# A change to a kernel

A Trainium2 kernel in raw Bass for eight cores. Each change is traced through the code before it is run; then its result is given, and at the end why.

## The inputs

From the reference program:

~~~python
D_MODEL = 2048
BATCH = 8
SEQ = 2048
DEPTH = 2
N_A_LAYERS = DEPTH // 2
N_B_LAYERS = DEPTH - N_A_LAYERS
NH_A = 8
DK_A = D_MODEL // 2 // NH_A
DV_A = D_MODEL // NH_A
QK_A = NH_A * DK_A
V_A = NH_A * DV_A
CONV_A = 4
CHUNK = 64
A_IN_COLS = 2 * QK_A + 3 * V_A + 2 * NH_A
NH_B = 16
DH_B = 128
W_B = NH_B * DH_B
QBLOCK = 128
ALPHA = (2.0 * DEPTH) ** 0.25
BETA = (8.0 * DEPTH) ** -0.25
LN_EPS = 1e-5
kernel_name = "yoco_mlstm_stickbreaking_hybrid"
def setup_inputs(seed: int = 0) -> dict:
    key = jax.random.key(seed)
    ks = jax.random.split(key, 16)
    f32 = jnp.float32
    nrm = lambda k, shape: jax.random.normal(k, shape, f32)
    x = nrm(ks[0], (BATCH, SEQ, D_MODEL))
    a_w_in = nrm(ks[1], (N_A_LAYERS, D_MODEL, A_IN_COLS)) * D_MODEL ** -0.5
    i_bias = 0.1 * nrm(ks[2], (N_A_LAYERS, NH_A))
    f_bias = jnp.linspace(3.0, 6.0, NH_A, dtype=f32)[None, :] + 0.1 * nrm(ks[3], (N_A_LAYERS, NH_A))
    a_gate_b = jnp.concatenate([i_bias, f_bias], axis=-1)
    a_conv_w = nrm(ks[4], (N_A_LAYERS, CONV_A, 2 * QK_A)) * CONV_A ** -0.5
    a_conv_b = 0.01 * nrm(ks[5], (N_A_LAYERS, 2 * QK_A))
    a_head_g = 1.0 + 0.02 * nrm(ks[6], (N_A_LAYERS, V_A))
    a_w_out = nrm(ks[7], (N_A_LAYERS, V_A, D_MODEL)) * (V_A ** -0.5) * BETA
    a_ln_g = 1.0 + 0.02 * nrm(ks[8], (N_A_LAYERS, D_MODEL))
    a_ln_b = 0.02 * nrm(ks[9], (N_A_LAYERS, D_MODEL))
    kv_w = nrm(ks[10], (D_MODEL, 2 * W_B)) * D_MODEL ** -0.5
    b_w_in = nrm(ks[11], (N_B_LAYERS, D_MODEL, 2 * W_B)) * D_MODEL ** -0.5
    b_w_out = nrm(ks[12], (N_B_LAYERS, W_B, D_MODEL)) * (W_B ** -0.5) * BETA
    b_ln_g = 1.0 + 0.02 * nrm(ks[13], (N_B_LAYERS, D_MODEL))
    b_ln_b = 0.02 * nrm(ks[14], (N_B_LAYERS, D_MODEL))
    return {"x": x, "a_w_in": a_w_in, "a_gate_b": a_gate_b, "a_conv_w": a_conv_w, "a_conv_b": a_conv_b,
            "a_head_g": a_head_g, "a_w_out": a_w_out, "a_ln_g": a_ln_g, "a_ln_b": a_ln_b,
            "kv_w": kv_w, "b_w_in": b_w_in, "b_w_out": b_w_out, "b_ln_g": b_ln_g, "b_ln_b": b_ln_b}
~~~

## The kernel

This version passes the check below. Parts that the changes do not touch are left out, as marked.

~~~python
import contextlib
import math
import numpy as np
import concourse.bass as bass
import concourse.mybir as mybir
from concourse.bass_utils import run_bass_kernel_spmd
F32 = mybir.dt.float32
BF16 = mybir.dt.bfloat16
AF = mybir.ActivationFunctionType
ALU = mybir.AluOpType
AX = mybir.AxisListType
S = 2048
D = 2048
KC = 16
NT = 16
NH_A = 8
NH_B = 16
NN = NH_A * NT
# ... lines 19 to 22 left out
K = 1024
SCALE = 128.0 ** -0.5
# ... lines 25 to 31 left out
class Plan:
# ... lines 33 to 46 left out
        self.busy, self.ring, self.slots = {}, 0, 19
        self.build()
    def e(self, *a):
        self.ev.append(a)
# ... lines 51 to 56 left out
    def qk_block(self, h, w, tb, first=False):
# ... lines 58 to 66 left out
        self.pend.append(j)
        if tb == 3 and 2 <= h < NH_A - 2:
            self.e("ldqk", h + 2, w)
        yield None
    def flush_silu(self):
        while self.pend:
            j = self.pend.pop(0)
            self.sil.append(j)
            self.e("silu", j)
    def abreast(self, gens):
        for _ in range(4):
            for g in gens:
                next(g)
    def g_tile(self, m, first=False):
        self.gbank.append(self.bank() if first else (1, 7)[m % 2])
        for c in range(0, KC, 4):
            self.e("g", m, c, c + 4)
            if c + 4 < KC:
                yield None
        self.slot[m] = x = min(y for y in range(self.slots) if y not in self.busy)
        self.busy[x] = m
        self.slotof.setdefault(x, []).append(m)
        self.e("gx", m)
        yield None
    def v_tile(self, m, first=False):
        self.vbank.append(self.bank() if first else 2)
        for c in range(0, KC, 8):
            self.e("v", m, c, c + 8)
            if c + 8 < KC:
                yield None
        self.e("vx", m)
        yield None
    def gv_stream(self):
# ... lines 100 to 106 stand in the diff
                    self.e("ldwoa", 2, -1)
    def free_slots(self, low):
        return max((self.slotof[x][-1] for x in self.slotof if x >= low), default=-1) if not any(x >= low for x in self.busy) else None
    def qk_stream(self):
        for h in range(2, NH_A):
            for tb in range(4):
                for w in range(2):
                    yield from self.qk_block(h, w, tb)
        self.e("ldwoa", 3, -1)
    def out_stream(self, X):
        o = self.out[X]
        for t in range(NT):
            self.ldx(X, t)
            self.e("needmid", X, t)
# ... lines 121 to 126 stand in the diff
            self.ldx(X, t + 1)
            for nb in range(4):
                q = 4 * t + nb
                self.ombank[X].append(o["banks"][q % len(o["banks"])])
                for c in range(0, KC, 4):
                    self.e("om", X, q, c, c + 4)
                    if c + 4 < KC:
                        yield None
                was, o["ev"] = o["ev"], q
                if was is not None:
                    self.e("ev", X, was)
                if not o["defer"] or nb == 3:
                    self.e("ev", X, q)
                    o["ev"] = None
                if nb in (1, 2) and o["fin"]:
                    self.finish(X, *o["fin"].pop(0))
                if nb == 2:
                    self.ldx(X, t + 2)
                if nb < 3:
                    yield None
            if X == "A" and self.xtp:
                self.e("xt", self.xtp.pop(0))
            self.e("norm", X, t)
            o["fin"] = [(t, 0), (t, 1)]
            if t == NT - 1:
                for f in o["fin"]:
                    self.finish(X, *f)
            yield None
    def finish(self, X, t, hf):
        i, q = t % 3, self.out[X]["q"]
        self.yst[X][t, hf] = (q, f"{X}y{i}{hf}{q}", self.nth(f"{X}y{i}{hf}{q}"))
        self.e("fin", X, t, hf)
        if X == "A" and hf == 1:
            self.xtp.append(t)
    def ldx(self, X, t):
        o = self.out[X]
        if t >= NT or t <= o["loaded"] or t > o["maxx"]:
# ... lines 164 to 169 left out
    def ld_mid(self, t):
        if t < NT and t > self.midl:
            self.midl = t
            self.e("ldmid", t)
# ... lines 174 to 190 left out
                order = [(0, 0), (0, 1), (0, 2), (1, 0), (1, 1), (1, 2), (0, 3), (1, 3)] + order[8:]
            for k, tb in order:
                j = len(self.pj)
                self.pj.append((h, "KQVZ"[k], tb))
                self.pjbank.append(self.pbank[j % len(self.pbank)])
                for c in range(0, KC, 4):
                    self.e("pj", j, c, c + 4)
                    if c + 4 < KC:
                        yield None
                if tb == 3:
                    self.ldwr(4 * h + k + 4)
                self.e("px", j)
                yield None
                if k == 3 and h == NH_B - 1 and tb < 2:
                    self.e("preload", tb)
                if k == 3 and tb == 3:
                    yield h
    def ldwr(self, u):
        if u < 64:
            self.e("ldwr", u)
    def bpull(self, n):
        for _ in range(n):
            if self.bdone >= NH_B - 1:
                return
            got = next(self.bstream, None)
            if got is not None:
                self.bdone = got
    def build(self):
        e = self.e
        self.out = {X: dict(banks=[1, 2, 3, 7] if X == "A" else [4, 5], ev=None, fin=[], defer=False, loaded=-1,
                            maxx=0 if X == "A" else NT, q="sp") for X in "AB"}
        self.xtp, self.midl = [], -1
        self.gst = {"done": -1, "loaded": 1, "used": -1}
# ... lines 224 to 231 stand in the diff
                e("gif", tb)
                self.flush_silu()
            else:
                e("gif", tb)
                if tb == 3:
                    e("gate1")
                for x, (h, w) in enumerate(heads):
                    for _ in self.qk_block(h, w, tb, True):
                        pass
                    if x:
                        was = self.pend.pop(0)
                        self.sil.append(was)
                        e("silu", was)
                    if tb == 3 and x < 3:
# ... lines 246 to 251 stand in the diff
                e("ldqk", 2, 0)
                e("ldqk", 2, 1)
                e("ldqk", 3, 0)
                e("ldqk", 3, 1)
            tiles = range(4 * tb, 4 * tb + 4)
            if tb == 0:
                self.abreast([self.g_tile(m, True) for m in tiles])
                gens = [self.v_tile(m, True) for m in tiles]
                for _ in range(2):
                    for g in gens:
                        next(g)
            else:
                for m in tiles:
                    for _ in self.g_tile(m, True):
                        pass
                    if m == 13:
                        e("gate5")
# ... lines 269 to 274 stand in the diff
        for i in range(2):
            e("ktr", i)
        e("sc", 0)
        e("kp", 0)
        given = 0
        for n in range(NN + 1):
            want = min(672, (516 * (n + 1)) // 100 if n < 100 else 516 + 6 * (n - 99)) - given
            given += want
            def fill(x):
                for _ in range(x):
                    next(gvs, None)
            if n + 1 < NN:
                e("sc", n + 1)
            if given < 672 or want:
                fill(want // 2)
            else:
                self.opfill("A", 1)
            if n + 1 < NN:
                e("kp", n + 1)
            if n < NN:
                e("st", n)
            if n >= 1:
                e("ob", n - 1)
            if given < 672 or want:
                fill(want - want // 2)
            else:
                self.opfill("A", 4 if n < NN else 3)
            if n >= 1:
                e("oc", n - 1)
            if n < NN:
                e("oa", n)
                del self.busy[self.slot[n]]
            self.flush_silu()
            if n >= 4:
                next(qks, None)
                next(qks, None)
            if n >= NN - 2 and n < NN:
# ... lines 312 to 320 stand in the diff
                    e("ldwoa", nb, self.free_slots(low))
                    self.slots = low
                    del woa[nb]
            if n == 120:
                self.ld_mid(0)
                self.ldx("A", 0)
            if n == 125:
                e("ldln", "A")
        assert not woa and given == 672
        self.bdone, self.bstream = -1, self.proj_stream()
        self.pbank = [4, 5, 1, 2, 3, 6]
        self.out["A"]["banks"] = [1, 2, 3, 7, 6, 4, 5]
        self.out["A"]["maxx"] = NT
        self.ldwr(0)
        self.ldwr(1)
        self.pull("A", 100000)
        self.ldwr(2)
        self.ldwr(3)
        self.bpull(24)
        e("xt", self.xtp.pop(0))
        self.bpull(8)
        self.pbank = [4, 5, 6]
        e("crossinit")
        while self.bdone < 0:
            self.bpull(1)
        last = False
        oB = self.out["B"]
        oB["defer"], oB["q"] = True, "pool"
        for k in range(NUN + 2):
            quota = 0
            if k < NUN:
                h = UNITS[k][0]
                while self.bdone < h:
# ... lines 354 to 370 left out
            elif last:
# ... lines 372 to 420 left out
        oB["defer"], oB["q"] = False, "sp"
# ... lines 422 to 428 left out
silu ACT has a q/k block in QT or KT
# ... lines 430 to 438 left out
gm POOL has an o/z tile's product times the head norm's scale
hg DVE has halved the scale of a head's norm
sc PE has a chunk's scores
stm DVE has a chunk's weighted scores
kp ACT has a chunk's weighted keys
num PE has a chunk's numerators
st PE has a chunk's state update
c32 DVE has the new state
cb ACT has the new state in bf16
oa DVE steps of a chunk's head norm, six each
rs POOL has a chunk's root
mk ACT has a chunk's mixed tile
pj PE has a cross projection block in its bank
pk ACT has moved a K, Q or V block
# ... lines 453 to 476 left out
        self.eng, self.sem, self.seen = eng, sem, {}
    def wait_ge(self, name, v):
        if v > self.seen.get(name, 0):
            self.seen[name] = v
            self.eng.wait_ge(self.sem(name), v)
def build():
# ... lines 483 to 489 left out
    a_g = dt_in("a_g", [NH_A, 128, KC, 512])
    a_v = dt_in("a_v", [NH_A, 128, KC, 256])
# ... lines 492 to 502 left out
    mid_a = nc.dram_tensor("mid_a", [NT, 128, D], BF16).ap()
    mid_b = nc.dram_tensor("mid_b", [4, 128, KC, 512], BF16).ap()
    plan = Plan()
    with contextlib.ExitStack() as es:
        M = es.enter_context(nc.sbuf_tensor("M", [128, 207 * 512], BF16))
# ... lines 508 to 510 left out
        def sem(name):
            if name not in sems:
                sems[name] = es.enter_context(nc.semaphore("s_" + name))
            return sems[name]
        for line in SEMS.split("\n"):
            if line:
                sem(line.split()[0])
        def mv(lo, cols, dt=BF16):
            nb = cols * (2 if dt == BF16 else 4)
            ap = M[:, lo // 2:(lo + nb) // 2]
            return ap if dt == BF16 else ap.bitcast(dt)
        class Bump:
            def __init__(self, lo, hi):
                self.p, self.hi = lo, hi
            def __call__(self, cols, dt=BF16):
                lo = self.p
                self.p += (cols * (2 if dt == BF16 else 4) + 31) // 32 * 32
                assert self.p <= self.hi, (self.p, self.hi)
                return mv(lo, cols, dt)
        def w16(lo, cols):
            return mv(lo, KC * cols).rearrange("p (c n) -> p c n", c=KC)
        al = Bump(205 * K + 640, 207 * K)
        IDB = al(128)
        MASKC = al(128, F32)
        STATS = [al(24, F32) for i in range(2)]
        MV = [al(2, F32) for i in range(2)]
        LS = [al(4, F32) for i in range(2)]
        NH = al(1, F32)
        XTv = mv(0, 4 * KC * 512).rearrange("p (b c j) -> p b c j", b=4, c=KC)
        WAG = [w16((64 + 24 * i) * K, 512) for i in range(2)]
        WAV = [w16((80 + 24 * i) * K, 256) for i in range(2)]
        WQK = [w16((112 + 4 * i) * K, 128) for i in range(4)]
        QT = mv(160 * K, 8 * 512).rearrange("p (b j) -> p b j", b=8)
        KT = mv(168 * K, 8 * 512).rearrange("p (b j) -> p b j", b=8)
        al = Bump(176 * K, 205 * K + 640)
        UB = [al(515, F32) for i in range(2)]
        ACC = [al(512, F32) for i in range(2)]
        VX = [al(VW) for i in range(4)] + [mv(160 * K - 1600 * (i + 1), VW) for i in range(15)]
# ... lines 549 to 556 stand in the diff
        STM = [al(128) for i in range(2)]
        KP = [al(128) for i in range(2)]
        WW = al(128, F32)
        FL = al(128, F32)
        DB = al(128, F32)
        PRT = al(80, F32)
        HALO = al(12, F32).rearrange("p (s k) -> p s k", s=4)
        Z3 = al(4, F32)
        BST = [al(6, F32) for i in range(2)]
        BMV = [al(2, F32) for i in range(2)]
        SS = [al(8, F32) for i in range(2)]
        al = Bump(128 * K, 160 * K - 15 * 1600)
        WGI = al(KC * 16).rearrange("p (c n) -> p c n", c=KC)
        ID32 = al(128, F32)
        ONE32 = al(128, F32)
        GB = al(16, F32)
        GI = al(128, F32)
        SPF = al(128, F32)
        BP = al(128, F32)
        AA = al(128, F32)
        TMP = al(128, F32)
        SMX = al(2, F32)
        ROW = al(512, F32)[0:1, :].rearrange("p (a b) -> p a b", a=4)
        SCN = al(3 * 136, F32)[0:1, :]
        SD0, SD1, SR2 = (SCN[:, 136 * i:136 * (i + 1)] for i in range(3))
# ... lines 582 to 588 stand in the diff
        VVs = [mv(144 * K + 4 * K * i, S).rearrange("p (t n) -> p t n", t=NT) for i in range(2)]
        VT = mv(152 * K, S)
        MS = [mv(156 * K + K * i, 512) for i in range(3)]
        SZ = [mv(80 * K + 2 * K * i, 512, F32) for i in range(NSZ)]
        al = Bump(176 * K, 205 * K + 640)
        U = [al(514, F32) for i in range(NU)]
        P = [al(514, F32) for i in range(NP)]
        A = [al(512) for i in range(6)] + [mv((106 + i) * K, 512) for i in range(4)]
        atl = [(al.p + 31) // 32 * 32, 160 * K, 164 * K]
        AT = [mv(lo, 2048).rearrange("p (j q) -> p j q", j=4) for lo in atl]
        al.p = atl[0] + 4 * K
        ZM = al(514)
        ZZ = al(2)
        WOBL = [64, 68, 72, 76, 90, 94, 98, 102, 120, 124, 144, 152, 112, 116, 168, 172]
        WOB = [mv(lo * K, 4 * 512).rearrange("p (c n) -> p c n", c=4) for lo in WOBL]
        MIDG = [w16(16 * i * K, 512) for i in range(2)]
        SCR = {"A": [[mv(lo, D // 2, F32) for lo in los] for los in
                     ((176 * K, 180 * K), (160 * K, 164 * K), (184 * K + 512, 188 * K + 512))],
               "B": [[mv(lo * K, D // 2, F32) for lo in los] for los in ((48, 52), (56, 60), (128, 136))]}
        LNG = {"A": mv(88 * K, D, F32), "B": mv(32 * K, D, F32)}
        LNB = {"A": mv(96 * K, D, F32), "B": mv(40 * K, D, F32)}
        XB = [mv((104 + 4 * i) * K, D) for i in range(2)]
        def sts(n):
            return n + 1 - (n + 1) // NT
        def kqv(j):
            return sum(kind != "Z" for _, kind, _ in plan.pj[:j + 1])
        def ms_before(z):
            return z // 3 - (z == 63)
        pjord = {p: j for j, p in enumerate(plan.pj)}
        kqvs = [kqv(j) for j in range(len(plan.pj))]
        zs_ = [j + 1 - kqvs[j] for j in range(len(plan.pj))]
        def before(m):
            x = plan.slotof[plan.slot[m]]
# ... lines 622 to 624 left out
        def blk(n):
            h, t = n // NT, n % NT
            return h, t, (4 * h + t // 4) % 8, slice((t % 4) * 128, (t % 4 + 1) * 128), t * 8 + h
        def tensor():
            pe, P_ = Engine(nc.tensor, sem), nc.tensor
            held = {}
            def take(bank, kind, x):
# ... lines 632 to 635 left out
                elif was == "ca":
                    pe.wait_ge("ca", y)
                elif was == "g":
                    pe.wait_ge("ge", y + 1)
                elif was == "v":
                    pe.wait_ge("ve", y + 1)
                elif was == "sc":
                    pe.wait_ge("stm", y + 1)
                elif was == "num":
                    pe.wait_ge("oa", 6 * y + 5)
                elif was == "st":
                    pe.wait_ge("c32", sts(y))
                elif was in ("omA", "omB"):
                    pe.wait_ge(was[2] + "ev", 2 * y + 1)
                elif was == "pj":
# ... lines 651 to 654 left out
                elif was == "fz":
                    pe.wait_ge("us", y + 1)
                elif was == "mix":
                    pe.wait_ge("mx", y + 1)
                elif was == "tp":
# ... lines 660 to 662 left out
            def qk(j, lo, hi):
# ... lines 664 to 666 left out
                if lo == 0:
# ... lines 668 to 670 left out
                for c in range(lo, hi):
# ... lines 672 to 704 left out
            def g(m, lo, hi):
                h, t = m // NT, m % NT
                bank = plan.gbank[m]
                if lo == 0:
# ... lines 709 to 711 left out
                for c in range(lo, hi):
# ... lines 713 to 718 left out
            def v(m, lo, hi):
                h, t = m // NT, m % NT
                bank = plan.vbank[m]
                if lo == 0:
                    take(bank, "v", m)
                    if h:
                        pe.wait_ge(f"d_wav{h % 2}", 16 * ((h + 1) // 2))
                for c in range(lo, hi):
                    if h == 0:
                        pe.wait_ge(f"d_v0{c // 8}", 16)
                    mm = P_.matmul(PS[bank][:, 0:256], lhsT=XTv[:, t // 4, c, (t % 4) * 128:(t % 4 + 1) * 128],
                                   rhs=WAV[h % 2][:, c, :], start=(c == 0), stop=(c == KC - 1))
                if hi == KC:
                    mm.then_inc(sem("vp"), 1)
            def sc(n):
                h, t, b, sl, col = blk(n)
                take(0, "sc", n)
                for w in range(2):
                    pe.wait_ge("silu", silord[plan.qkord[h, w, t // 4]] + 1)
                P_.matmul(PS[0][:, 0:128], lhsT=KT[:, b, sl], rhs=QT[:, b, sl], start=True, stop=True).then_inc(sem("sc"), 1)
            def st(n):
                h, t, b, sl, col = blk(n)
                nb = 4 + n % 2
                take(nb, "num", n)
                pe.wait_ge("stm", n + 1)
                pe.wait_ge("ve", n + 1)
                pe.wait_ge("iv", 2)
                mm = P_.matmul(PS[nb][:, 0:257], lhsT=STM[n % 2], rhs=VX[plan.slot[n]], start=True, stop=(t == 0))
                if t > 0:
                    pe.wait_ge("cb", sts(n - 1))
                    mm = P_.matmul(PS[nb][:, 0:257], lhsT=QT[:, b, sl], rhs=CB, start=False, stop=True)
                mm.then_inc(sem("num"), 1)
                if t < NT - 1:
                    take(6, "st", n)
                    pe.wait_ge("kp", n + 1)
                    P_.matmul(PS[6][:, 0:257], lhsT=KP[n % 2], rhs=VX[plan.slot[n]], start=True, stop=True).then_inc(sem("st"), 1)
            def om(X, q, lo, hi):
                t, nb = q // 4, q % 4
                bank = plan.ombank[X][q]
# ... lines 758 to 764 stand in the diff
                        pe.wait_ge("mx", 60 + t // 4 + 1)
                    else:
# ... lines 767 to 773 stand in the diff
                            pe.wait_ge("d_wob2", 32)
                        if nb == 3:
                            pe.wait_ge("d_wob3", 64)
                        lhsT = MIDG[t // 4 % 2][:, c, (t % 4) * 128:(t % 4 + 1) * 128]
                        rhs = WOB[4 * nb + c // 4][:, c % 4, :]
                    mm = P_.matmul(PS[bank][:, :], lhsT=lhsT, rhs=rhs, start=(c == 0), stop=(c == KC - 1))
                if hi == KC:
                    mm.then_inc(sem(X + "om"), 1)
            def pj(j, lo, hi):
                h, kind, tb = plan.pj[j]
                u = 4 * h + "KQVZ".index(kind)
                bank = plan.pjbank[j]
                if lo == 0:
                    take(bank, "pj", j)
                    pe.wait_ge(f"d_wr{u % 4}", 16 * (u // 4 + 1))
                    for p in range(2):
                        pe.wait_ge(f"d_x1t{p}", 16 * (2 * tb + 2))
                for c in range(lo, hi):
                    mm = P_.matmul(PS[bank][:, :], lhsT=WR[u % 4][:, c, :], rhs=XTv[:, tb, c, :],
                                   start=(c == 0), stop=(c == KC - 1))
                if hi == KC:
                    mm.then_inc(sem("pj"), 1)
            def fz(k, i):
                h, gq, sb = UNITS[k]
                n, w = 4 * k + i, width(k, i)
                take(n % 3, "fz", n)
                pe.wait_ge("pk", kqvs[pjord[h, "Q", gq]])
                pe.wait_ge("pk", kqvs[pjord[h, "K", sb]])
                t0 = gq * 512 + i * 128
                P_.matmul(PS[n % 3][:, 0:w], lhsT=QTs[h % 2][:, t0:t0 + 128],
                          rhs=KTs[h % 2][:, sb * 512:sb * 512 + w], start=True, stop=True).then_inc(sem("zf"), 1)
            tbuf = [PT, PS[6][:, :].bitcast(BF16)]
            def tp(k, pr):
# ... lines 807 to 834 left out
            own = dict(qk=qk, gif=gif, gate2=gate2, gate3=gate3, gate4=gate4, gate5=gate5, g=g, v=v, sc=sc,
                       st=st, om=om, pj=pj, fz=fz, tp=tp, av=av)
# ... lines 837 to 839 left out
        def scalar():
            ac, A_ = Engine(nc.scalar, sem), nc.scalar
            def qkx(j):
# ... lines 843 to 845 left out
                if tb == 0:
                    ac.wait_ge("iv", 5)
                    A_.copy(out=UB[u][:, 0:3], in_=Z3[:, 0:3]).then_inc(sem("u"), 1)
                else:
                    ac.wait_ge("u", ucum[plan.qkord[h, w, tb - 1] + 1])
                    A_.copy(out=UB[u][:, 0:3], in_=HALO[:, hl, :]).then_inc(sem("u"), 1)
                ac.wait_ge("qk", j + 1)
                A_.copy(out=UB[u][:, 3:515], in_=PS[bank][:, :]).then_inc(sem("u"), 1)
                if tb < 3:
                    ac.wait_ge("u", ucum[j] + 1)
                    A_.copy(out=HALO[:, hl, :], in_=PS[bank][:, 509:512]).then_inc(sem("u"), 1)
            def silu(j):
                h, w, tb = plan.qk[j]
                b = (4 * h + tb) % 8
                ac.wait_ge("acc", 4 * (j + 1))
                if h >= 2:
                    ac.wait_ge("num", NT * (h - 2) + 4 * tb + 4)
                A_.activation(out=(QT, KT)[w][:, b, :], in_=ACC[j % 2], func=AF.Silu).then_inc(sem("silu"), 1)
            def gate1():
                ac.wait_ge("cv", 1)
                A_.activation(out=TMP, in_=SPF, func=AF.Exp, scale=-1.0).then_inc(sem("ca"), 1)
                ac.wait_ge("ca", 1)
                A_.activation(out=SPF, in_=TMP, func=AF.Ln, bias=1.0, scale=1.0).then_inc(sem("ca"), 1)
            def gate5():
                ac.wait_ge("cv", 12)
                A_.activation(out=WW, in_=TMP, func=AF.Exp, bias=-0.5 * math.log(128.0), scale=1.0).then_inc(sem("ca"), 1)
                ac.wait_ge("cv", 13)
                A_.activation(out=FL, in_=BP, func=AF.Exp).then_inc(sem("ca"), 1)
                A_.activation(out=DB, in_=PS[7][:, 128:256], func=AF.Exp).then_inc(sem("ca"), 1)
            def gx(m):
                p, x = m % 2, plan.slot[m]
                ac.wait_ge("g", m + 1)
                ac.wait_ge("gt", m - 1)
                ac.wait_ge("oa", 6 * before(m) + 6)
                A_.activation(out=GT[x], in_=PS[plan.gbank[m]][:, 0:256], func=AF.Tanh, scale=0.5)
                A_.activation(out=GZ[p], in_=PS[plan.gbank[m]][:, 256:512], func=AF.Silu).then_inc(sem("ge"), 1)
            def vx(m):
                x, y = plan.slot[m], before(m)
                ac.wait_ge("vp", m + 1)
                if y >= 0 and y % NT < NT - 1:
                    ac.wait_ge("st", sts(y))
                elif y >= 0:
                    ac.wait_ge("num", y + 1)
                A_.copy(out=VX[x][:, 0:256], in_=PS[plan.vbank[m]][:, 0:256]).then_inc(sem("ve"), 1)
# ... lines 890 to 900 stand in the diff
                    ac.wait_ge("c32", sts(n))
                    ac.wait_ge("num", n + 1)
                    ac.wait_ge("ca", 5)
                    A_.activation(out=CB, in_=C32, func=AF.Copy, scale=DB[:, col + 8:col + 9]).then_inc(sem("cb"), 1)
# ... lines 905 to 912 stand in the diff
                for hf in range(2):
                    seg = SCR[X][t % 3][hf]
                    A_.activation(out=seg, in_=seg, func=AF.Identity, bias=LS[p][:, 3:4],
                                  scale=LS[p][:, 1:2]).then_inc(sem(X + "xn"), 1)
            def fin(X, t, hf):
                if X == "A":
                    ac.wait_ge("Afin", 2 * (2 * t + hf) + 2)
                    ac.wait_ge(f"d_x1t{t % 2}", 16 * (t // 2))
                    if t == 0:
                        ac.wait_ge("vp", NN)
                    A_.copy(out=XB[t % 2][:, hf * 1024:(hf + 1) * 1024], in_=SCR[X][t % 3][hf]).then_inc(sem("Axb"), 1)
            def px(j):
                h, kind, tb = plan.pj[j]
                bank = plan.pjbank[j]
                bsl = slice(tb * 512, (tb + 1) * 512)
                ac.wait_ge("pj", j + 1)
                if kind == "Z":
                    z = 4 * h + tb
                    ac.wait_ge("mx", z - NSZ + 1)
                    if z < NSZ:
                        ac.wait_ge("Aom", 64)
                    A_.activation(out=SZ[z % NSZ], in_=PS[bank][:, :], func=AF.Sigmoid).then_inc(sem("sg"), 1)
                elif kind == "V":
                    ac.wait_ge(f"d_vt{tb}", 16 * h)
                    ac.wait_ge("Aom", 64)
                    A_.copy(out=VT[:, bsl], in_=PS[bank][:, :]).then_inc(sem("pk"), 1)
                else:
                    ac.wait_ge("Aom", 64)
                    ac.wait_ge("zf", 40 * (h - 1))
                    A_.copy(out=(KTs if kind == "K" else QTs)[h % 2][:, bsl], in_=PS[bank][:, :]).then_inc(sem("pk"), 1)
            def fz(k, i):
                n, w = 4 * k + i, width(k, i)
                ac.wait_ge("zf", n + 1)
                ac.wait_ge("sn", n - NU + 1)
                A_.activation(out=U[n % NU][:, 512 - w:512], in_=PS[n % 3][:, 0:w], func=AF.Sigmoid,
                              scale=-SCALE).then_inc(sem("us"), 1)
            tbuf = [PT, PS[6][:, :].bitcast(BF16)]
            def tp(k, pr):
# ... lines 951 to 953 left out
                for jj in range(2):
                    j = 2 * pr + jj
                    f0 = j * 128 if sb == gq else 0
                    cp = A_.copy(out=AT[k % NAT][:, j, f0:512], in_=tbuf[pr][:, jj * 512 + f0:(jj + 1) * 512])
# ... lines 958 to 960 left out
            own = dict(qkx=qkx, silu=silu, gate1=gate1, gate5=gate5, gx=gx, vx=vx, kp=kp, st=st, ob=ob, norm=norm,
# ... lines 962 to 965 left out
        def vector():
# ... lines 967 to 977 left out
            def hgs(h):
# ... lines 979 to 994 left out
            def gate1():
# ... lines 996 to 998 left out
                V.tensor_tensor(out=SPF.rearrange("p (t h) -> p t h", h=8), in0=g3[:, :, 8:16],
                                in1=GB[:, 8:16].unsqueeze(1).broadcast_to([128, NT, 8]), op=ALU.add).then_inc(sem("cv"), 1)
                V.tensor_tensor(out=GI.rearrange("p (t h) -> p t h", h=8), in0=g3[:, :, 0:8],
                                in1=GB[:, 0:8].unsqueeze(1).broadcast_to([128, NT, 8]), op=ALU.add).then_inc(sem("cv"), 1)
# ... lines 1003 to 1036 left out
            def sc(n):
                h, t, b, sl, col = blk(n)
                ve.wait_ge("sc", n + 1)
                ve.wait_ge("ca", 3)
                ve.wait_ge("num", n - 1)
                V.scalar_tensor_tensor(out=STM[n % 2], in0=PS[0][:, 0:128], scalar=WW[:, col:col + 1],
                                       in1=MASKC, op0=ALU.mult, op1=ALU.mult).then_inc(sem("stm"), 1)
            def st(n):
                h, t, b, sl, col = blk(n)
                if t == NT - 1:
                    return
                ve.wait_ge("st", sts(n))
                ve.wait_ge("cb", sts(n) - 1)
                if t == 0:
                    V.tensor_copy(out=C32, in_=PS[6][:, 0:257]).then_inc(sem("c32"), 1)
                else:
                    ve.wait_ge("ca", 5)
                    ve.wait_ge("c32", sts(n) - 1)
                    V.scalar_tensor_tensor(out=C32, in0=C32, scalar=DB[:, col:col + 1], in1=PS[6][:, 0:257],
                                           op0=ALU.mult, op1=ALU.add).then_inc(sem("c32"), 1)
            def oa(n):
                h, t, b, sl, col = blk(n)
                p, nb = n % 2, 4 + n % 2
                ss = lambda i: SS[p][:, i:i + 1]
                ve.wait_ge("num", n + 1)
                V.bn_stats(out=BST[p], in_=PS[nb][:, 0:256]).then_inc(sem("oa"), 1)
                ve.wait_ge("cv", 14)
                V.tensor_scalar(out=ss(4), in0=PS[nb][:, 256:257], scalar1=-1.0, scalar2=FL[:, col:col + 1],
                                op0=ALU.mult, op1=ALU.max).then_inc(sem("oa"), 1)
                ve.wait_ge("oa", 6 * n + 2)
                V.tensor_scalar(out=ss(0), in0=PS[nb][:, 256:257], scalar1=ss(4), scalar2=RT_EPS,
                                op0=ALU.max, op1=ALU.mult).then_inc(sem("oa"), 1)
                V.bn_aggr(out=BMV[p], in_=BST[p]).then_inc(sem("oa"), 1)
                ve.wait_ge("oa", 6 * n + 4)
                ve.wait_ge("mk", n - 1)
                ve.wait_ge("gm", n + 1)
                V.scalar_tensor_tensor(out=HB[p], in0=PS[nb][:, 0:256], scalar=BMV[p][:, 0:1], in1=GT[plan.slot[n]],
                                       op0=ALU.subtract, op1=ALU.mult).then_inc(sem("oa"), 1)
                V.scalar_tensor_tensor(out=ss(1), in0=ss(0), scalar=ss(0), in1=BMV[p][:, 1:2],
                                       op0=ALU.mult, op1=ALU.add).then_inc(sem("oa"), 1)
            def ev(X, q):
                t, nb = q // 4, q % 4
                seg = SCR[X][t % 3][nb // 2][:, (nb % 2) * 512:(nb % 2 + 1) * 512]
                ve.wait_ge(X + "om", q + 1)
                _, slot, v = plan.xld[X][t, nb // 2]
# ... lines 1082 to 1085 left out
                V.bn_stats(out=STATS[t % 2][:, nb * 6:(nb + 1) * 6], in_=seg).then_inc(sem(X + "ev"), 1)
# ... lines 1087 to 1113 left out
            def crossinit():
                for q in range(NT):
# ... lines 1116 to 1125 left out
            rev = lambda ap, lo, hi: ap[:, lo:hi][:, ::-1]
# ... lines 1127 to 1167 left out
            own = dict(hgs=hgs, qkx=qkx, gate1=gate1, gate2=gate2, gate3=gate3, gate4=gate4, gate5=gate5, gx=gx, sc=sc, st=st,
                       oa=oa, ev=ev, norm=norm, fin=fin, px=px, crossinit=crossinit, sn=sn, sb=sb, mix=mix)
# ... lines 1170 to 1172 left out
        def load_x(q, X, t):
            for hf in range(2):
# ... lines 1175 to 1186 left out
                elif t == 0:
                    q.wait_ge("silu", 64)
                elif t <= 2:
                    q.wait_ge("num", NN)
                    q.wait_ge("oa", 6 * NN)
                    q.wait_ge("gt", NN)
                    q.wait_ge("st", sts(NN - 1))
# ... lines 1194 to 1201 left out
        def gpsimd():
# ... lines 1203 to 1215 left out
            def ldg(h):
                if h >= 2:
                    po.wait_ge("g", NT * (h - 1))
                G.dma_start(out=WAG[h % 2], in_=a_g[h]).then_inc(sem(f"d_wag{h % 2}"), 16)
                if h >= 2:
                    po.wait_ge("vp", NT * (h - 1))
                G.dma_start(out=WAV[h % 2], in_=a_v[h]).then_inc(sem(f"d_wav{h % 2}"), 16)
            WQ0 = mv(112 * K, 4 * KC * 128).rearrange("p (s n) -> p s n", s=4)
# ... lines 1224 to 1247 left out
            po.wait_ge("d_xt1", 80)
            ldg(1)
            def gx(m):
                h, x = m // NT, plan.slot[m]
# ... lines 1252 to 1254 left out
            def oa(n):
                p = n % 2
                po.wait_ge("iv", 3)
                po.wait_ge("oa", 6 * n + 6)
                G.tensor_tensor(out=SS[p][:, 2:3], in0=SS[p][:, 1:2], in1=NH, op=ALU.pow).then_inc(sem("rs"), 1)
            def ldwoa(nb, n):
                if nb == 0:
# ... lines 1262 to 1264 left out
                if nb < 2:
                    po.wait_ge("oa", 6 * n + 6)
                    po.wait_ge("num", n + 1)
                    po.wait_ge("st", sts(n))
                elif nb == 3:
                    po.wait_ge("qk", 64)
                elif nb == 2:
                    po.wait_ge("g", 112)
                G.dma_start(out=WOA[nb], in_=a_wo[nb]).then_inc(sem(f"d_woa{nb}"), 16)
# ... lines 1274 to 1277 left out
            def ldwr(u):
                if u < 4:
                    po.wait_ge("kp", NN)
                    po.wait_ge("num", NN)
                    if u >= 2:
                        po.wait_ge("Aom", 64)
# ... lines 1284 to 1286 left out
            def ldwob(i, after):
                nb, q = i // 4, i % 4
                if after >= 0:
                    po.wait_ge("sb", after + 1)
                po.wait_ge("Aom", 64)
                po.wait_ge("Aev", 128)
                if i in (10, 11):
                    po.wait_ge("av", 2 * LASTU)
                    po.wait_ge("pj", len(plan.pj))
                    for tb in range(4):
                        po.wait_ge(f"d_vt{tb}", 256)
                elif i >= 12:
                    po.wait_ge("pj", len(plan.pj))
                elif 4 <= i < 8:
                    for t in range(13, 16):
                        _, yslot, yv = plan.yst["A"][t, 1]
                        po.wait_ge("d_" + yslot, yv)
                    for p in range(2):
                        po.wait_ge(f"d_x1t{p}", 128)
                G.dma_start(out=WOB[i], in_=b_wo[nb][:, q * 4:(q + 1) * 4, :]).then_inc(sem(f"d_wob{0 if i < 10 else nb}"), 16)
            def ldx(X, t):
                if plan.xld[X][t, 0][0] == "pool":
                    load_x(po, X, t)
            def fin(X, t, hf):
                if plan.yst[X][t, hf][0] == "pool":
                    store_y(po, X, t, hf)
            own = dict(gx=gx, oa=oa, ldg=ldg, ldqk=ldqk, ldwoa=ldwoa, norm=norm, ldwr=ldwr, ldwob=ldwob, ldx=ldx, fin=fin)
            for name, *a in plan.ev:
                if name in own:
                    own[name](*a)
        def sync():
            sp, Q = Engine(nc.sync, sem), nc.sync
            Q.dma_start(out=PRT, in_=a_par).then_inc(sem("d_par"), 16)
            Q.dma_start(out=GB, in_=a_gate_b.partition_broadcast(128)).then_inc(sem("d_par"), 16)
# ... lines 1321 to 1343 stand in the diff
            def ldln(X):
                if X == "A":
                    sp.wait_ge("g", NN)
                else:
                    sp.wait_ge("pj", len(plan.pj))
                Q.dma_start(out=LNG[X], in_=(a_ln_g if X == "A" else b_ln_g).partition_broadcast(128)).then_inc(sem(f"d_{X}ln"), 16)
                Q.dma_start(out=LNB[X], in_=(a_ln_b if X == "A" else b_ln_b).partition_broadcast(128)).then_inc(sem(f"d_{X}ln"), 16)
            def fin(X, t, hf):
                if plan.yst[X][t, hf][0] == "sp":
                    store_y(sp, X, t, hf)
            def xt(t):
                sp.wait_ge("Axb", 2 * t + 2)
                sp.wait_ge("g", NN)
                sp.wait_ge("vp", NN)
                sp.wait_ge("qk", 64)
                Q.dma_start_transpose(out=XTv[:, t // 4, :, (t % 4) * 128:(t % 4 + 1) * 128], in_=XB[t % 2]).then_inc(sem(f"d_x1t{t % 2}"), 16)
            def px(j):
                h, kind, tb = plan.pj[j]
                if kind == "V":
                    sp.wait_ge("pk", kqvs[j])
                    if h >= 2:
                        sp.wait_ge("av", 20 * (h - 1))
                    Q.dma_start_transpose(out=VVs[h % 2][:, 4 * tb:4 * tb + 4, :], in_=VT[:, tb * 512:(tb + 1) * 512]).then_inc(sem(f"d_vt{tb}"), 16)
            def sb(k, i):
                n, w = 4 * k + i, width(k, i)
                if k >= LASTU:
                    return
                sp.wait_ge("sb", n + 1)
                sp.wait_ge("av", 2 * (k - NAT) + 2)
                Q.dma_start_transpose(out=AT[k % NAT][:, 0:w // 128, i * 128:(i + 1) * 128], in_=A[n % NA][:, 0:w]).then_inc(sem(f"d_tr{n % NA}"), 16)
            def mix(k):
                h, gq, sb_ = UNITS[k]
                z = 4 * h + gq
                if h == NH_B - 1 and gq < 2:
                    return
                sp.wait_ge("mx", z + 1)
                Q.dma_start(out=mid_b[gq][:, h, :], in_=MS[z % 3]).then_inc(sem(f"d_ms{z % 3}"), 16)
            def stored(g, hs):
                for h in hs:
                    z = 4 * h + g
                    sp.wait_ge(f"d_ms{z % 3}", 16 * (ms_before(z) + 1))
            def preload(g):
                sp.wait_ge("pj", len(plan.pj))
                stored(g, range(NH_B - 1))
                Q.dma_start(out=MIDG[g][:, 0:15, :], in_=mid_b[g][:, 0:15, :]).then_inc(sem(f"d_midg{g}"), 16)
            def midg(g):
                sp.wait_ge("Bom", 16 * (g - 1))
                stored(g, range(NH_B))
                Q.dma_start(out=MIDG[g % 2], in_=mid_b[g]).then_inc(sem(f"d_midg{g % 2}"), 16)
            own = dict(ldhg=ldhg, ktr=ktr, oc=oc, ldmid=ldmid, ldx=ldx, ldln=ldln, fin=fin, xt=xt, px=px, sb=sb, mix=mix, preload=preload, midg=midg)
# ... lines 1394 to 1396 left out
            for X in "AB":
                for t in range(NT):
                    for hf in range(2):
                        _, slot, v = plan.yst[X][t, hf]
                        sp.wait_ge("d_" + slot, v)
# ... lines 1402 to 1415 left out
def kernel(**inputs):
# ... lines 1417 to 1419 left out
    og = wi[:, 4096:6144].reshape(D, NH_A, 1, 256)
    zg = wi[:, 6144:8192].reshape(D, NH_A, 1, 256)
# ... lines 1422 to 1452 left out
~~~

## The check

Each version is built for the chip and then run in the instruction-level simulator with its race detector on. The run must end, and the outputs must be finite and agree with the reference within bounds. A version can fail by a data race, a semaphore race, a deadlock, NaN or inf, wrong values, a read of memory that it has not written, or a refusal by the build. The simulator fills memory that was never written with NaN and refuses most reads of bytes that still belong to an earlier tile.

## Change 1, to the kernel above

~~~diff
--- before.py
+++ after.py
@@ -100,7 +100,11 @@
         for m in range(NT, NN):
             yield from self.g_tile(m)
             yield from self.v_tile(m)
+            if m % NT == 5 and 3 <= m // NT + 1 < NH_A:
+                self.e("hgs", m // NT + 1)
             if m % NT == NT - 1:
+                if m // NT + 2 < NH_A:
+                    self.e("ldhg", m // NT + 2)
                 if m // NT + 2 < NH_A:
                     self.e("ldg", m // NT + 2)
                 if m // NT == 6:
@@ -121,6 +125,7 @@
             if X == "A":
                 self.ld_mid(t)
                 self.ld_mid(t + 1)
+                self.ld_mid(t + 2)
             elif t % 4 == 0:
                 self.gst["used"] = t // 4 - 1
                 self.try_load()
@@ -224,8 +229,6 @@
         self.live = {X: self.out_stream(X) for X in "AB"}
         self.left = {"A": 15, "B": 0}
         heads = [(h, w) for h in range(2) for w in range(2)]
-        e("ldhg", 0)
-        e("ldhg", 1)
         for tb in range(4):
             if tb < 2:
                 self.abreast([self.qk_block(h, w, tb, True) for h, w in heads])
@@ -246,6 +249,9 @@
                         e(("gate2", "gate3", "gate4")[x])
                 self.flush_silu()
             if tb == 0:
+                e("ldhg", 0)
+                e("ldhg", 1)
+            if tb == 1:
                 e("hgs", 0)
                 e("hgs", 1)
             if tb == 3:
@@ -269,6 +275,8 @@
                     for _ in self.v_tile(m, True):
                         pass
         e("ldg", 2)
+        e("ldhg", 2)
+        e("hgs", 2)
         qks, gvs = self.qk_stream(), self.gv_stream()
         ktr = 0
         woa = {0: (14, 30), 1: (4, 92)}
@@ -312,9 +320,6 @@
                 self.opfill("A", 1)
             if n % 4 == 3 and (n + 5) // 4 < 32:
                 e("ktr", (n + 5) // 4)
-            if n % NT == NT - 1 and n // NT + 2 < NH_A:
-                e("ldhg", n // NT + 2)
-                e("hgs", n // NT + 2)
             for nb in list(woa):
                 low, start = woa[nb]
                 if n >= start and self.free_slots(low) is not None:
@@ -549,8 +554,8 @@
         GT = [al(256, F32) for i in range(4)] + [mv(160 * K - 1600 * (i + 1) + 544, 256, F32) for i in range(15)]
         GZ = [al(256, F32) for i in range(2)]
         HB = [al(256, F32) for i in range(2)]
-        MK = [al(256) for i in range(2)]
-        KN = [al(512).rearrange("p (t d) -> p t d", t=4) for i in range(3)]
+        MK = [al(256) for i in range(4)]
+        KN = [al(512).rearrange("p (t d) -> p t d", t=4) for i in range(2)]
         HGR = [al(256, F32) for i in range(2)]
         C32 = al(VW, F32)
         CB = al(VW)
@@ -582,7 +587,7 @@
         hv = lambda ap: ap.rearrange("p (h t) -> p h t", h=8)
         th = lambda ap: ap.rearrange("p (t h) -> p h t", h=8)
         WOA = [w16(lo * K, 512) for lo in (128, 144, 64, 112)]
-        MIDL = [w16((80 + 4 * i) * K, 128) for i in range(2)]
+        MIDL = [w16(lo * K, 128) for lo in (80, 84, 194)]
         WR = [w16(lo * K, 128) for lo in (168, 172, 112, 116)]
         QTs = [mv(128 * K + 4 * K * i, S) for i in range(2)]
         KTs = [mv(136 * K + 4 * K * i, S) for i in range(2)]
@@ -758,7 +763,7 @@
                 if lo == 0:
                     take(bank, "om" + X, q)
                     if X == "A":
-                        pe.wait_ge(f"d_midl{t % 2}", 16 * (t // 2 + 1))
+                        pe.wait_ge(f"d_midl{t % 3}", 16 * (t // 3 + 1))
                         pe.wait_ge(f"d_woa{nb}", 16)
                     elif t < 8:
                         pe.wait_ge(f"d_midg{t // 4}", 16)
@@ -767,7 +772,7 @@
                         pe.wait_ge(f"d_midg{t // 4 % 2}", 32)
                 for c in range(lo, hi):
                     if X == "A":
-                        lhsT, rhs = MIDL[t % 2][:, c, :], WOA[nb][:, c, :]
+                        lhsT, rhs = MIDL[t % 3][:, c, :], WOA[nb][:, c, :]
                     else:
                         pe.wait_ge("d_wob0", 160)
                         if nb == 2 and c >= 8:
@@ -890,11 +895,11 @@
             def kp(n):
                 h, t, b, sl, col = blk(n)
                 i = n // 4
-                ac.wait_ge(f"d_kn{i % 3}", 16 * (i // 3 + 1))
+                ac.wait_ge(f"d_kn{i % 2}", 16 * (i // 2 + 1))
                 ac.wait_ge("ca", 3)
                 if n >= 2:
                     ac.wait_ge("st", sts(n - 2))
-                A_.activation(out=KP[n % 2], in_=KN[i % 3][:, n % 4, :], func=AF.Copy, scale=WW[:, col:col + 1]).then_inc(sem("kp"), 1)
+                A_.activation(out=KP[n % 2], in_=KN[i % 2][:, n % 4, :], func=AF.Copy, scale=WW[:, col:col + 1]).then_inc(sem("kp"), 1)
             def st(n):
                 h, t, b, sl, col = blk(n)
                 if t < NT - 1:
@@ -905,8 +910,8 @@
             def ob(n):
                 p = n % 2
                 ac.wait_ge("rs", n + 1)
-                ac.wait_ge(f"d_mk{p}", 16 * (n // 2))
-                A_.activation(out=MK[p], in_=HB[p], func=AF.Copy, scale=SS[p][:, 2:3]).then_inc(sem("mk"), 1)
+                ac.wait_ge(f"d_mk{n % 4}", 16 * (n // 4))
+                A_.activation(out=MK[n % 4], in_=HB[p], func=AF.Copy, scale=SS[p][:, 2:3]).then_inc(sem("mk"), 1)
             def norm(X, t):
                 p = t % 2
                 ac.wait_ge(X + "nm", 3 * t + 3)
@@ -1321,23 +1326,30 @@
             def ldhg(h):
                 if h >= 2:
                     sp.wait_ge("gm", NT * (h - 1))
+                else:
+                    sp.wait_ge("d_xt1", 32)
                 Q.dma_start(out=HGR[h % 2], in_=a_hg[:, h * 256:(h + 1) * 256].partition_broadcast(128)).then_inc(sem(f"d_hg{h % 2}"), 16)
             def ktr(i):
                 h, tb = i // 4, i % 4
                 sp.wait_ge("silu", silord[plan.qkord[h, 1, tb]] + 1)
-                sp.wait_ge("kp", 4 * (i - 3) + 4)
-                Q.dma_start_transpose(out=KN[i % 3], in_=KT[:, i % 8, :]).then_inc(sem(f"d_kn{i % 3}"), 16)
+                sp.wait_ge("kp", 4 * (i - 2) + 4)
+                Q.dma_start_transpose(out=KN[i % 2], in_=KT[:, i % 8, :]).then_inc(sem(f"d_kn{i % 2}"), 16)
             def oc(n):
-                h, t, p = n // NT, n % NT, n % 2
+                h, t, p = n // NT, n % NT, n % 4
                 sp.wait_ge("mk", n + 1)
                 Q.dma_start(out=mid_a[t][:, h * 256:(h + 1) * 256], in_=MK[p]).then_inc(sem(f"d_mk{p}"), 16)
             def ldmid(t):
                 sp.wait_ge("vp", 112)
-                if t >= 2:
-                    sp.wait_ge("Aom", 4 * (t - 1))
+                if t == 2:
+                    sp.wait_ge("num", NN)
+                    sp.wait_ge("oa", 6 * NN)
+                    sp.wait_ge("st", sts(NN - 1))
+                    sp.wait_ge("mk", NN)
+                elif t >= 3:
+                    sp.wait_ge("Aom", 4 * (t - 2))
                 n = NT * (NH_A - 1) + t
-                sp.wait_ge(f"d_mk{n % 2}", 16 * (n // 2 + 1))
-                Q.dma_start_transpose(out=MIDL[t % 2], in_=mid_a[t]).then_inc(sem(f"d_midl{t % 2}"), 16)
+                sp.wait_ge(f"d_mk{n % 4}", 16 * (n // 4 + 1))
+                Q.dma_start_transpose(out=MIDL[t % 3], in_=mid_a[t]).then_inc(sem(f"d_midl{t % 3}"), 16)
             def ldx(X, t):
                 if plan.xld[X][t, 0][0] == "sp":
                     load_x(sp, X, t)
~~~

### Trace

1. Hunks, in order.
   - `gv_stream`: `hgs` for heads 3 to 7 at m%16==5, `ldhg` for heads 3 to 7 at m%16==15.
   - `out_stream`: extra `ld_mid(t + 2)`.
   - `build`: `ldhg` 0 and 1 move to the end of tb 0, `hgs` 0 and 1 to tb 1; `ldhg 2`, `hgs 2` after `ldg 2`; the per-chunk pair is removed.
   - Buffers: MK 2 to 4 slots, KN 3 to 2 slots.
   - `MIDL` gains a third tile at 194 K.
   - PE `om`: `d_midl{t % 3}`, `MIDL[t % 3]`.
   - ACT `kp`: `KN[i % 2]`, `d_kn{i % 2}`. ACT `ob`: `MK[n % 4]`, `d_mk{n % 4}`.
   - SP: `ldhg` waits `d_xt1` 32 for h below 2; `ktr` on two slots; `oc` on four MK slots; `ldmid` on three slots, with new waits at t == 2.

2. Layout from 176 K, in bytes. VW is not printed. The GT tiles sit 544 after the VX tiles and VX is used with 257 columns, so a 544-byte tile is taken. UB 2×2080 = 4160; ACC to 8256; VX to 10432; GT to 14528; GZ to 16576; HB to 18624; MK 4×512 to 20672; KN 2×1024 to 22720. MK plus KN was 1024+3072 and is now 2048+2048, so the total is unchanged and the Bump limit is not touched.

3. MIDL[2] covers 194 K to 198 K, which is offset 18432 to 22528. It therefore lies on the last 192 bytes of HB[1], on all four MK slots, on KN[0], and on most of KN[1]. SCR["A"] ends at 192.5 K and does not meet it.

4. KN on two slots: does `ktr(i)` overwrite a block still being read? It waits `kp` ≥ 4(i-2)+4, so ktr(2) waits for kp 4, and ktr(31) waits for kp 120, which covers kp(119). ktr(31) is emitted at n = 119, after kp(120) was emitted, so SP can get there. `kp` waits `d_kn{i % 2}` at 16*(i//2+1): i=0 gives 16, i=31 gives 256. Closed by the two waits.

5. MK on four slots: ob(n) waits `d_mk{n % 4}` ≥ 16*(n//4). ob(4) waits for 16, which is oc(0); ob(127) waits d_mk3 ≥ 496, the 31 DMAs through oc(123). The slot counts match, and only one DMA per semaphore is in flight. HB is still guarded by `ve.wait_ge("mk", n - 1)`.

6. Head scale. ldhg(h) for h ≥ 2 waits `gm` 16(h-1); head 3 is emitted after gx(31), and its wait is for gm 32. hgs(3) comes at m = 37, after ldhg(3) in the list; hgs(2) follows ldhg 2. Heads 2 to 7 each appear once. Body of `hgs` is left out. No cycle shows: gm 16 depends only on events emitted earlier.

7. `sp.wait_ge("d_xt1", 32)`: which DMAs raise it? POOL waits `d_xt1` 80, so several DMAs share it, and the Trainium skill's DMA page warns that two DMAs in flight on one semaphore can fill a partial count. HGR does not depend on those bytes, so the wait only delays. The lines that issue these DMAs are left out, so whether a semaphore race is reported stays open.

8. `om` on MIDL. t=0 waits d_midl0 16, t=1 d_midl1 16, t=2 d_midl2 16, t=3 d_midl0 32, t=15 d_midl0 96. `ldmid(t)` for t ≥ 3 waits `Aom` 4(t-2): ldmid(3) waits for Aom 4, which ends the reads of tile 0. This rotation holds.

9. When is ldmid(2) issued? `given` reaches 672 at n = 125 (516+6*26), where `want` is still 6. At n = 126 `want` is 0 and `opfill("A", 1)` runs between sc(127) and kp(127). The body of opfill is left out; if it advances the out stream there, that first advance emits ldmid(1) and ldmid(2), ldmid(0) having come at n = 120. On that reading ldmid(2) precedes oc(125), oc(126) and oc(127) in SP's list.

10. Does SP then hang? ldmid(2) waits num 128, oa 768, st 120 and mk 128. ob(125), ob(126) and ob(127) need d_mk1, d_mk2 and d_mk3 at 496, given by oc(121), oc(122) and oc(123), all issued earlier. Last ktr and `ldln` also come earlier. PE's om of t=0 needs d_midl0, already loaded. So mk 128 is reached and SP goes on; no deadlock shows.

11. What does ldmid(2) order for the bytes it writes? HB[1]: its last reader is ob(127), covered by `sp.wait_ge("mk", NN)`. KN: kp(127) is earlier on ACT, a strict FIFO queue, than ob(127). MK writes by ACT: also covered by mk 128. MK reads are made by the DMAs `Q.dma_start(out=mid_a[t]..., in_=MK[p])`, and `d_mk0..3` report those. The last DMA of each slot brings its count to 512.

12. ldmid(2) has n = 114, so its wait is `d_mk2` ≥ 16*(28+1) = 464. Earlier, ldmid(0) waited d_mk0 464 and ldmid(1) d_mk1 464. Those cover oc(112), oc(113) and oc(114). mk 128 carries a little more through ob's own waits: oc up to 123 has completed. The reads by oc(124) to oc(127), one from each MK slot, are waited for by nothing before the transpose writes MIDL[2].

13. Could the common SP queue order them? The skill's DMA page says that DMAs through the same engine are not ordered and that the completion semaphore is the order available. Under step 9, moreover, oc(125) to oc(127) are issued after the transpose, so they can store bytes of MIDL[2] into mid_a[13..15], or overwritten reads for head 7. Even if opfill deferred everything past oc(127), the missing `d_mk` 512 waits leave the conflict.

14. Later users of 194 K: A of the cross phase is reached through px, which waits `Aom` 64; DVE's crossinit follows ev(A, 63), which waits Aom 64. No fault there.

15. Forecast. The waits added at t == 2 name the engines' uses of the old bytes but omit the DMA reads of MK. The unordered write of MIDL[2] against oc(124) to oc(127) is present on every schedule, so the race detector should report it, before the wrong mid_a values reach an output comparison. The `d_xt1` wait of step 7 is a smaller, unsettled risk.

Verdict before the run: it fails with a data race (chance of passing: 6 in 100).

### Result

The version failed with a data race.

~~~text
RaceCondition: Single-core race (core 0)
WRITE(M) without proper synchronization with prior op READ(M) that updates s_d_mk0 to 512, but this WRITE only waited on s_d_mk0 >= 496. Both are SDMA packets (numbered per (queue, engine) ring, over the whole run, in the order their producers registered them): prior is packets on HWDGE queue of SP (qSPDynamicHW) engines 0,1,2,3,4,5,6,7,8,9,10,11,12,13,14,15 (#169 on engine 0); current is packets on HWDGE queue of SP (qSPDynamicHW) engines 0,1,2,3,4,5,6,7,8,9,10,11,12,13,14,15 (#173 on engine 0): the two DMAs spray these bytes over their engines differently (or the simulator does not know whic [cut]
Prior Instruction I-1295 :  SP DMACopy out=[dt.bfloat16@mid_a_set+3147520:[[2048, 128], [1, 256]]] in=[dt.bfloat16@M_set+99424:[[105984, 128], [1, 256]]] queue=qSPDynamicHW mode=Copy oob_is_err=True cce_op=AluOpType.bypass single_packet=False ant_dge_precooked=True  update:S[s_d_mk0]+=16
Current Instruction I-1306 :  SP DmaTransposeAnt out=[dt.bfloat16@M_set+99328:[[105984, 128], [128, 16], [1, 128]]] in=[dt.bfloat16@mid_a_set+524288:[[2048, 128], [1, 2048]]] tile_src_rows=16 tile_src_cols=128  update:S[s_d_midl2]+=16
~~~

## Trying a fix

Step 12 found this: s_d_mk0 at 512 is oc(124)'s completion; ldmid(2)'s transpose inherits only 496. A repair can wait for all four d_mk counts at 512, issued after oc(127): under step 9's order, the waits alone would block SP before oc(125).

~~~diff
--- before.py
+++ after.py
@@ -126,5 +126,6 @@
                 self.ld_mid(t)
                 self.ld_mid(t + 1)
-                self.ld_mid(t + 2)
+                if t:
+                    self.ld_mid(t + 2)
             elif t % 4 == 0:
                 self.gst["used"] = t // 4 - 1
@@ -333,4 +334,6 @@
                 e("ldln", "A")
         assert not woa and given == 672
+        self.ld_mid(1)
+        self.ld_mid(2)
         self.bdone, self.bstream = -1, self.proj_stream()
         self.pbank = [4, 5, 1, 2, 3, 6]
@@ -1346,4 +1349,6 @@
                     sp.wait_ge("st", sts(NN - 1))
                     sp.wait_ge("mk", NN)
+                    for p in range(4):
+                        sp.wait_ge(f"d_mk{p}", 512)
                 elif t >= 3:
                     sp.wait_ge("Aom", 4 * (t - 2))
~~~

Each MK slot has 32 stores, so 512 covers the last read. After the loop, oc(127) already precedes ldmid(2) on SP, and no wait points forward. The 15 likely opfill steps stay inside tile 0's 16 yields, so tile 1 cannot request ldmid(2) early. Tile 0 needs only MIDL[0]. Remaining risks are the left-out opfill body and a fault later in the output or cross phase that the early stop hid. Chance of passing: 85 in 100.

The patched version passed the check.

The run confirms that the three hunks together remove the reported race without a deadlock (it was not run on a chip). The patch cures the fault and keeps all three tiles, but gives up the early issue of `ldmid(2)`. With `d_mk` at 512, the kept `mk` wait adds nothing. No run tested the reordering alone, and `self.ld_mid(1)` is likely a no-op. The 15 `opfill` steps, marked likely, rest on its left-out body.

## Why change 1 failed

The rule is from the Trainium skill's DMA page: a DMA's completion semaphore gives the order, and nothing orders DMAs across the 16 engines. `mk` counts ACT's writes of `MK`, not the stores that read it. Before the change `MIDL`, at 80 K and 84 K, never touched `MK`.

A chip could be harmed (not run): a read on one DMA engine and a write on another are unordered, and on the likely order of step 9 later stores can send overwritten bytes.

The trace in hindsight. Step 12 decided it, down to the count of 496 carried through `ob`. One detail is false: step 1 puts `ldhg` 0 and 1 at the end of `tb` 0, but the `g` and `v` tiles of `tb` 0 are emitted after them; nothing later rests on it.

Step 2 took 544 bytes for `VW`, which is not printed; the message's 99424, an element offset, is byte 198848 and confirms that layout. Step 9, and the part of step 13 built on it, rested on the left-out body of `opfill`; the gap from #169 to #173 fits `LNG`, `LNB` and `ldmid(1)` in between but does not prove it. Step 13 left out that within one ring a later packet's write comes after an earlier packet's read; across engines that gives nothing.

The `d_xt1` doubt of step 7 also stands in the patched version, since the repair does not touch it, so the simulator accepts it; that says nothing about a chip.

To carry over. When a new tile is laid over buffers that DMAs still read out, check that its first write waits for those DMAs' completion counts, not only for the engine that filled the buffers, and, where the same engine issues them, that they are queued ahead of the wait.
